# A change to a kernel

A Trainium2 kernel in Tile. Each change is traced through the code before it is run; then its result is given, and at the end why.

## The inputs

From the reference program:

~~~python
D_MODEL = 1024
BATCH = 1
SEQ = 512
DEPTH = 1
NSA_HEADS = 16
NSA_KV_GROUPS = 2
NSA_HEADS_PER_GROUP = NSA_HEADS // NSA_KV_GROUPS
NSA_HEAD_DIM = 64
CMP_BLOCK = 32
CMP_STRIDE = 16
CMP_HIDDEN = 256
SLC_BLOCK = 64
SLC_TOPN = 16
WINDOW = 512
Q_BLOCK = 128
ROPE_THETA = 500000.0
ROPE_DIM = NSA_HEAD_DIM // 4
FORCED_SCORE = 1.0e4
RET_HEADS = 8
RET_KEY_DIM = 64
RET_VAL_DIM = 128
RET_CHUNK = 128
RET_ROPE_THETA = 10000.0
D_FF = 2816
EPS = 1e-6
GN_EPS = 1e-5
NEG_INF = -1e30
NSA_Q_W = NSA_HEADS * NSA_HEAD_DIM
NSA_KV_W = NSA_KV_GROUPS * NSA_HEAD_DIM
NSA_GATE_W = 3 * NSA_HEADS
RET_QK_W = RET_HEADS * RET_KEY_DIM
RET_V_W = RET_HEADS * RET_VAL_DIM
IN_WIDTHS = (NSA_Q_W, NSA_KV_W, NSA_KV_W, NSA_KV_W, NSA_KV_W, NSA_KV_W, NSA_KV_W,
             NSA_GATE_W, RET_QK_W, RET_QK_W, RET_V_W, RET_V_W, 2 * D_MODEL)
D_IN = sum(IN_WIDTHS)
kernel_name = "hybrid_nsa_retention_macaron"
_drawn_inputs = setup_inputs
def setup_inputs(seed: int = 0) -> dict:
    key = jax.random.key(seed)
    ks = jax.random.split(key, 24)
    f32 = jnp.float32
    def w(k, shape, fan_in):
        return jax.random.normal(k, shape, f32) * (fan_in ** -0.5)
    def gain(k, shape):
        return 1.0 + 0.02 * jax.random.normal(k, shape, f32)
    L = DEPTH
    return {
        "x": jax.random.normal(ks[0], (BATCH, SEQ, D_MODEL), f32),
        "ffn1_norm": gain(ks[1], (L, D_MODEL)),
        "ffn1_w_gate": w(ks[2], (L, D_MODEL, D_FF), D_MODEL),
        "ffn1_w_up": w(ks[3], (L, D_MODEL, D_FF), D_MODEL),
        "ffn1_w_down": w(ks[4], (L, D_FF, D_MODEL), D_FF),
        "mix_norm": gain(ks[5], (L, D_MODEL)),
        "w_in": w(ks[6], (L, D_MODEL, D_IN), D_MODEL),
        "cmp_pos_emb": 0.1 * jax.random.normal(ks[7], (L, CMP_BLOCK, NSA_HEAD_DIM), f32),
        "cmp_k_w1": w(ks[8], (L, CMP_BLOCK * NSA_HEAD_DIM, CMP_HIDDEN), CMP_BLOCK * NSA_HEAD_DIM),
        "cmp_k_w2": w(ks[9], (L, CMP_HIDDEN, NSA_HEAD_DIM), CMP_HIDDEN),
        "cmp_v_w1": w(ks[10], (L, CMP_BLOCK * NSA_HEAD_DIM, CMP_HIDDEN), CMP_BLOCK * NSA_HEAD_DIM),
        "cmp_v_w2": w(ks[11], (L, CMP_HIDDEN, NSA_HEAD_DIM), CMP_HIDDEN),
        "ret_gn_gain": gain(ks[12], (L, RET_HEADS, RET_VAL_DIM)),
        "w_branch_nsa": w(ks[13], (L, NSA_Q_W, D_MODEL), NSA_Q_W),
        "w_branch_ret": w(ks[14], (L, RET_V_W, D_MODEL), RET_V_W),
        "w_out": w(ks[15], (L, D_MODEL, D_MODEL), D_MODEL),
        "ffn2_norm": gain(ks[16], (L, D_MODEL)),
        "ffn2_w_gate": w(ks[17], (L, D_MODEL, D_FF), D_MODEL),
        "ffn2_w_up": w(ks[18], (L, D_MODEL, D_FF), D_MODEL),
        "ffn2_w_down": w(ks[19], (L, D_FF, D_MODEL), D_FF),
        "final_norm": gain(ks[20], (D_MODEL,)),
    }
def setup_inputs(seed=0):
    import zlib
    import numpy as np
    out = dict(_drawn_inputs(seed))
    spreads = {}
    factors = {'ffn1_norm': 5.488,
     'mix_norm': 4.097,
     'cmp_pos_emb': 46.688,
     'ret_gn_gain': 23.187,
     'ffn2_norm': 20.517,
     'final_norm': 25.781}
    for name, (base, spread) in spreads.items():
        noise = np.random.default_rng([zlib.crc32(name.encode()), seed]).standard_normal(out[name].shape)
        drawn = base * np.exp(spread * noise) if base else spread * noise
        out[name] = __import__('jax').numpy.asarray(drawn.astype(out[name].dtype))
    for name, factor in factors.items():
        out[name] = (out[name] * factor).astype(out[name].dtype)
    return out
~~~

## The kernel

This version passes the check below. Parts that the changes do not touch are left out, as marked.

~~~python
import numpy as np
from contextlib import ExitStack
import concourse.bass as bass
import concourse.tile as tile
from concourse import mybir
from concourse.masks import make_identity
from concourse._compat import with_exitstack
F32 = mybir.dt.float32
F32R = mybir.dt.float32r
AF = mybir.ActivationFunctionType
ALU = mybir.AluOpType
AX = mybir.AxisListType
PSUM = bass.MemoryType.PSUM
W1, W2, W3 = 1, .6, .6
D = 1024
S = 512
NT = 4
ND = 8
DFF = 2816
NF = 22
EPS = 1e-6
GN_EPS = 1e-5
C_Q, C_KC, C_KW, C_QR, C_KR, C_VR, C_GR, C_GA, C_GB = 0, 1024, 1536, 1840, 2352, 2864, 3888, 4912, 5936
class Layer:
    def __init__(self, ctx, tc, a, out):
        self.ctx, self.tc, self.nc, self.a, self.out = ctx, tc, tc.nc, a, out
    def split(self, hi, lo, src, he="act", le="dve"):
        nc = self.nc
        if he == "act":
            nc.scalar.activation(hi, src, AF.Copy)
        elif he == "pool":
            nc.gpsimd.tensor_scalar(hi, src, 1.0, 1.0, op0=ALU.mult, op1=ALU.mult)
        else:
            nc.vector.tensor_copy(hi, src)
        eng = nc.vector if le == "dve" else nc.gpsimd
        eng.tensor_tensor(lo, src, hi.bitcast(F32), op=ALU.subtract)
    def wgroup(self, nk, W, parts, he="act", le="dve", ring=None, rb=None):
        nc = self.nc
        ring, rb = ring or self.ring, rb or self.rb
        raw = ring.tile([128, nk, W], F32, name="raw", bufs=rb[0])
        for off, ap in parts:
            w = ap.shape[-1]
            nc.sync.dma_start(out=raw[:, :, off:off + w], in_=ap)
        hi = ring.tile([128, nk, W], F32R, name="whi", bufs=rb[1])
        lo = ring.tile([128, nk, W], F32R, name="wlo", bufs=rb[2])
        self.split(hi, lo, raw, he, le)
        return hi, lo
    def mm3(self, ps, ah, al, bh, bl, start, stop):
        mm = self.nc.tensor.matmul
        mm(ps, ah, bh, start=start, stop=False)
        mm(ps, ah, bl, start=False, stop=False)
        mm(ps, al, bh, start=False, stop=stop)
    def dense_T(self, pool, c0s, nk, xh, xl, he="act", le="dve"):
        W = sum(n for _, n in c0s)
        kg = max(1, self.gw // W)
        ps = [pool.tile([128, 512], F32, name="mm") for _ in range(W // 128)]
        for k0 in range(0, nk, kg):
            n = min(kg, nk - k0)
            parts, off = [], 0
            for (src, c0), cn in c0s:
                parts.append((off, src[k0 * 128:(k0 + n) * 128, c0:c0 + cn].rearrange("(k p) c -> p k c", p=128)))
                off += cn
            hi, lo = self.wgroup(n, W, parts, he, le)
            for kk in range(n):
                k = k0 + kk
                for t in range(W // 128):
                    ts = slice(t * 128, t * 128 + 128)
                    self.mm3(ps[t], hi[:, kk, ts], lo[:, kk, ts], xh[k], xl[k], k == 0, k == nk - 1)
                yield 0.0054 * W
        return ps
    def dense_N(self, pool, w, c0, W, nk, xh, xl, he="act", le="dve"):
        kg = max(1, self.gw // W)
        per = 512 // W if W in (256, 512) else 1
        ps = [pool.tile([128, 512], F32, name="mm") for _ in range(NT // per)]
# ... lines 75 to 86 left out
    def run(gen):
        while True:
            try:
                next(gen)
            except StopIteration as e:
                return e.value
    def pull(self):
        while self.bg:
            try:
                return next(self.bg[0])
            except StopIteration:
                self.bg.pop(0)
        return None
    def need(self, there):
        while not there():
            assert self.pull() is not None
    def weave(self, main, bg, drain=False, scale=1.0):
        self.bg = bg
        credit = 0.0
        for amount in main:
            credit += amount * scale
            while credit > 0:
                c = self.pull()
                if c is None:
                    break
                credit -= c
        while drain and self.pull() is not None:
            pass
    def norm_prep(self, pool, gname, nat=False):
        nc = self.nc
        g = self.gains[gname]
        xh, xl = [], []
        ss = self.tmp.tile([128, S], F32, name="ss", bufs=1)
        for k in range(ND):
            h = self.xt.tile([128, S], F32R, name="xh", bufs=8)
            l = self.xt.tile([128, S], F32R, name="xl", bufs=8)
            nc.scalar.activation(h, self.xT[k], AF.Copy, scale=g[:, k:k + 1])
            nc.vector.scalar_tensor_tensor(l, self.xT[k], g[:, k:k + 1], h.bitcast(F32), op0=ALU.mult, op1=ALU.subtract)
            xh.append(h)
            xl.append(l)
            if k == 0:
                nc.scalar.activation(ss, self.xT[k], AF.Square)
            else:
                sq = self.tmp.tile([128, S], F32, name="sq", bufs=2)
                nc.scalar.activation(sq, self.xT[k], AF.Square)
                nc.gpsimd.tensor_tensor(ss, ss, sq, op=ALU.add)
        self.ss = ss
        return xh, xl
    def rstd(self, pool):
        nc = self.nc
        ss = self.ss
        ps = pool.tile([128, S], F32, name="mm")
        for t in range(NT):
            nc.tensor.matmul(ps[:, 2 * t:2 * t + 2], ss[:, t * 128:t * 128 + 128], self.ones[:, 0:2], start=t == 0, stop=t == NT - 1)
        sd = self.small.tile([128, NT], F32, name="sd", bufs=2)
        nc.scalar.activation(sd, ps[:, 0:2 * NT].rearrange("p (t o) -> p t o", o=2)[:, :, 0], AF.Sqrt, bias=self.eps, scale=1.0 / D)
        rn = self.small.tile([128, NT], F32, name="rn", bufs=2)
        nc.vector.reciprocal(rn, sd)
        ps2 = pool.tile([128, S], F32, name="mm")
        for t in range(NT):
            dg = self.small.tile([128, 128], F32, name="dg", bufs=2)
            nc.vector.tensor_scalar(dg, self.ident, rn[:, t:t + 1], None, op0=ALU.mult)
            nc.tensor.matmul(ps2[:, t * 128:t * 128 + 128], self.ones, dg, start=t == 0, stop=t == NT - 1)
        R = self.tmp.tile([128, S], F32, name="R", bufs=1)
        nc.scalar.activation(R, ps2, AF.Copy)
        return rn, R
    def ffn_act(self, pool, apool, wg, wu, xh, xl):
        nc = self.nc
        ah, al = [], []
        R = None
        for c in range(NF // 2):
            ps = self.run(self.dense_T(pool, [((wg, c * 256), 256), ((wu, c * 256), 256)], ND, xh, xl))
            if R is None:
                _, R = self.rstd(pool)
            for u in range(2):
                gt = apool.tile([128, S], F32, name="gt", bufs=2)
                nc.vector.tensor_tensor(gt, ps[u], R, op=ALU.mult)
                sg = apool.tile([128, S], F32, name="sg", bufs=2)
                nc.scalar.activation(sg, gt, AF.Silu)
                wr = apool.tile([128, S], F32, name="wr", bufs=2)
                nc.gpsimd.tensor_tensor(wr, sg, R, op=ALU.mult)
                av = apool.tile([128, S], F32, name="av", bufs=2)
                nc.vector.tensor_tensor(av, ps[2 + u], wr, op=ALU.mult)
                h = apool.tile([128, S], F32R, name="ah", bufs=NF)
                l = apool.tile([128, S], F32R, name="al", bufs=NF)
# ... lines 172 to 175 left out
    def ffn1(self):
        nc, a = self.nc, self.a
        with self.tc.tile_pool(name="ps1", bufs=8, space=PSUM, reuse_waits="tile") as pool, self.tc.tile_pool(name="ring1", bufs=1, reuse_waits="tile") as self.ring, self.tc.tile_pool(name="act1", bufs=1, reuse_waits="tile") as apool:
            self.rb, self.gw = (3, 2, 2), 1024
            for k in range(ND):
                self.xT.append(self.res.tile([128, S], F32, name="xT", bufs=8))
            for k in range(ND):
                ps = pool.tile([128, S], F32, name="mm")
# ... lines 184 to 193 left out
    def rope16(self, q, t_cc, t_ss, H, rows=128):
        nc = self.nc
        A = self.small.tile([128, 8, 16], F32, name="rA", bufs=3)[0:rows, 0:H, :]
        B = self.small.tile([128, 8, 16], F32, name="rB", bufs=3)[0:rows, 0:H, :]
        cc = t_cc.unsqueeze(1).broadcast_to([rows, H, 16])
        s1 = t_ss[:, 0:8].unsqueeze(1).broadcast_to([rows, H, 8])
        s2 = t_ss[:, 8:16].unsqueeze(1).broadcast_to([rows, H, 8])
        nc.vector.tensor_tensor(A, q[:, :, 0:16], cc, op=ALU.mult)
        nc.vector.tensor_tensor(B[:, :, 0:8], q[:, :, 8:16], s1, op=ALU.mult)
        nc.vector.tensor_tensor(B[:, :, 8:16], q[:, :, 0:8], s2, op=ALU.mult)
        nc.vector.tensor_tensor(q[:, :, 0:16], A, B, op=ALU.add)
    def transp4(self, pool, tag, srcs, dst, eng="act"):
        nc = self.nc
        ps = pool.tile([128, S], F32, name="tt", tag=tag)
        for t in range(NT):
            nc.tensor.matmul(ps[:, t * 128:t * 128 + 128], srcs[t], self.identR, start=t == 0, stop=t == NT - 1)
        if eng == "act":
            nc.scalar.activation(dst, ps, AF.Copy)
        else:
            nc.vector.tensor_copy(dst, ps)
    def kv_natural(self, pool, ps, rn, c0, W):
        nc = self.nc
        out = []
        for t in range(NT):
            o = self.st.tile([128, W], F32, name=f"kvn{c0}", bufs=4)
            nc.scalar.activation(o, ps[t][:, c0:c0 + W], AF.Copy, scale=rn[:, t:t + 1])
            out.append(o)
        return out
    def dup_natural(self, ps, rn):
        out = []
        for t in range(NT):
            o = self.m.tile([128, 4, 2, 64], F32, name="dup", tag="m", bufs=self.NM)
            src = ps[t][:, 0:256].rearrange("p (g d) -> p g d", d=64).unsqueeze(2).broadcast_to([128, 4, 2, 64])
            self.nc.scalar.activation(o, src, AF.Copy, scale=rn[:, t:t + 1])
            out.append(o)
        return out
    def heads_T(self, pool, nat, br):
        nc = self.nc
        hh, ll = [], []
        for t in range(NT):
            k = nat[t].rearrange("p (g d) -> p g d", g=2)
            self.rope16(k, self.nsa_cc[:, t, :], self.nsa_ss[:, t, :], 2)
            hl = self.m.tile([128, 2, 2, 2, 64], F32R, name="khl", tag="m", bufs=self.NM)
            h, l = hl[:, 0], hl[:, 1]
            kb = k.unsqueeze(2).broadcast_to([128, 2, 2, 64])
            nc.scalar.activation(h, kb, AF.Copy)
            nc.vector.tensor_tensor(l, kb, h.bitcast(F32), op=ALU.subtract)
            hh.append(h)
            ll.append(l)
            yield 0.5
        yield 1.5
        for g in range(2):
            th = self.m.tile([128, S], F32R, name="kTh", tag="m", bufs=self.NM)
            tl = self.m.tile([128, S], F32R, name="kTl", tag="m", bufs=self.NM)
            self.transp4(pool, "mm", [hh[t][:, g].rearrange("p a d -> p (a d)") for t in range(NT)], th)
            self.transp4(pool, "mm", [ll[t][:, g].rearrange("p a d -> p (a d)") for t in range(NT)], tl, "dve")
            self.kT[br, g] = (th, tl)
            yield 1.5
    def heads_V(self, nat, br):
        nc = self.nc
        v = self.m.tile([128, NT, 128], F32R, name="v0", tag="m", bufs=self.NM), self.m.tile([128, NT, 128], F32R, name="v1", tag="m", bufs=self.NM)
        for t in range(NT):
            for g in range(2):
                src = nat[t][:, g * 64:g * 64 + 64]
                nc.scalar.activation(v[g][:, t, 0:64], src, AF.Copy)
                nc.vector.tensor_tensor(v[g][:, t, 64:128], src, v[g][:, t, 0:64].bitcast(F32), op=ALU.subtract)
        for g in range(2):
            self.V[br, g] = v[g]
    def compress(self, pool, dup, which):
        nc, a = self.nc, self.a
        w1, w2 = a[f"cmp_{which}_w1"][0], a[f"cmp_{which}_w2"][0]
        mt = lambda shape, dt, name: self.m.tile(shape, dt, name=name, tag="m", bufs=self.NM)
        blk = [mt([128, 8, 2, 31], F32, "blk") for _ in range(2)]
        for g in range(2):
            ps = pool.tile([128, S], F32, name="mm")
            for t in range(NT):
                nc.tensor.transpose(ps[:, t * 128:t * 128 + 128], dup[t][:, g].rearrange("p a d -> p (a d)"), self.ident)
            TT = mt([128, S], F32, "TT")
# ... lines 272 to 279 left out
        for kh in range(2):
# ... lines 281 to 285 left out
        hk = self.st.tile([128, 2, 2, 32], F32, name="hk", bufs=1)
        nc.gpsimd.memset(hk, 0.0)
        ps = pool.tile([128, S], F32, name="mm")
# ... lines 289 to 294 left out
        hn = self.st.tile([62, 256], F32, name="hn", bufs=1)
        nc.scalar.activation(hn, ps[0:62, 0:256], AF.Gelu_apprx_tanh)
        ps = pool.tile([128, S], F32, name="mm")
# ... lines 298 to 301 left out
        w2r = self.st.tile([128, 2, 64], F32, name="w2r", bufs=1)
        nc.gpsimd.dma_start(out=w2r, in_=w2.rearrange("(k p) c -> p k c", p=128))
        w2h = self.st.tile([128, 2, 64], F32R, name="w2h", bufs=1)
        w2l = self.st.tile([128, 2, 64], F32R, name="w2l", bufs=1)
        self.split(w2h, w2l, w2r)
        yield 2.0
        if which == "k":
            hh = self.st.tile([128, 2, 64], F32R, name="hkh", bufs=1)
            hl = self.st.tile([128, 2, 64], F32R, name="hkl", bufs=1)
            self.split(hh, hl, hk.rearrange("p m g n -> p m (g n)"))
            ps = pool.tile([128, S], F32, name="mm")
            for m in range(2):
                self.mm3(ps[0:64, 0:64], hh[:, m], hl[:, m], w2h[:, m], w2l[:, m], m == 0, m == 1)
            kc = self.st.tile([64, 1, 64], F32, name="kc", bufs=1)
            nc.scalar.activation(kc[:, 0], ps[0:64, 0:64], AF.Copy)
            self.rope16(kc, self.cmp_cc, self.cmp_ss, 1, 64)
            h = self.st.tile([64, 2, 64], F32R, name="kch", bufs=1)
            l = self.st.tile([64, 2, 64], F32R, name="kcl", bufs=1)
# ... lines 320 to 324 left out
            for i, x in enumerate((h, l)):
                ps = pool.tile([128, S], F32, name="mm")
                nc.tensor.matmul(ps[:, 0:64], x.rearrange("p a d -> p (a d)"), self.identR[0:64, 0:64], start=True, stop=True)
                o = self.qs.tile([128, 2, 32], F32R, name=f"kcT{i}", bufs=1)
                nc.scalar.activation(o, ps[:, 0:64].rearrange("p (g n) -> p g n", g=2), AF.Copy)
                self.kcT.append(o)
        else:
            self.vcB = []
            for g in range(2):
                hb = self.st.tile([128, 2, 4, 32], F32, name="hb", bufs=2)
                nc.vector.tensor_copy(hb, hk[:, :, g].unsqueeze(2).broadcast_to([128, 2, 4, 32]))
                hh = self.st.tile([128, 2, 128], F32R, name="hvh", bufs=2)
                hl = self.st.tile([128, 2, 128], F32R, name="hvl", bufs=2)
                self.split(hh, hl, hb.rearrange("p m b n -> p m (b n)"))
                ps = pool.tile([128, S], F32, name="mm")
                for m in range(2):
                    self.mm3(ps[:, 0:64], hh[:, m], hl[:, m], w2h[:, m], w2l[:, m], m == 0, m == 1)
                vb = self.qs.tile([128, 4, 128], F32R, name=f"vcB{g}", bufs=1)
# ... lines 343 to 347 left out
    def q_quarter(self, pool, rn8, c, xh, xl, he="act", le="dve"):
        nc = self.nc
        ps = yield from self.dense_N(pool, self.a["w_in"][0], C_Q + c * 256, 256, ND, xh, xl, he, le)
        hl = []
        for t in range(NT):
            q = self.qs.tile([128, 4, 64], F32, name="qn", bufs=2)
            nc.scalar.activation(q.rearrange("p h d -> p (h d)"), ps[t], AF.Copy, scale=rn8[:, t:t + 1])
            self.rope16(q, self.nsa_cc[:, t, :], self.nsa_ss[:, t, :], 4)
            x = self.qs.tile([128, 4, 128], F32R, name="qhl", bufs=4)
# ... lines 357 to 360 left out
    def q_finish(self, tpool, tag, c):
        for h in range(4):
            qt = self.m.tile([128, S], F32R, name="qT", tag="m", bufs=self.NM)
            self.transp4(tpool, tag, [x[:, h] for x in self.qhl[c]], qt, "act" if h % 2 else "dve")
            self.qT[c * 4 + h] = qt
            yield 0.3
    def cmp_scores(self, g):
# ... lines 368 to 370 left out
        for i in range(NT):
            ps = self.psS.tile([128, 8, 32], F32, name="s")
# ... lines 373 to 376 left out
            sc = self.qs.tile([128, 8, 32], F32, name="sc", bufs=4)
# ... lines 378 to 380 left out
            mx = self.small.tile([128, 8], F32, name="cmx", bufs=2)
# ... lines 382 to 385 left out
            sm = self.small.tile([128, 8], F32, name="csm", bufs=2)
            nc.vector.tensor_reduce(sm, sc, op=ALU.add, axis=AX.X)
            nc.vector.tensor_scalar(sm, sm, 1e-20, None, op0=ALU.max)
            rc = self.small.tile([128, 8], F32, name="crc", bufs=2)
# ... lines 390 to 397 left out
        for b in range(2):
            ps = self.psS.tile([128, S], F32, name="t", tag="s")
            for i in range(NT):
                nc.tensor.transpose(ps[:, i * 128:i * 128 + 128], pcs[i][:, b * 4:b * 4 + 4].rearrange("p h n -> p (h n)"), self.ident)
            h = self.m.tile([128, S], F32R, name="pch", tag="m", bufs=self.NM)
            l = self.m.tile([128, S], F32R, name="pcl", tag="m", bufs=self.NM)
            self.split(h, l, ps)
            self.pcT.append((h, l))
            yield 1.0
    def scores(self, u):
# ... lines 408 to 410 left out
        self.need(lambda: h in self.qT)
        qs = self.qT[h][:, i * 128:i * 128 + 128]
        P = self.pp.tile([128, 2, S if i > 1 else 256], F32, name="P" + str(i // 2), bufs=2)
        nm = self.small.tile([128, 2], F32, name="nm", bufs=4)
        sm = self.small.tile([128, 2], F32, name="sm", bufs=4)
        for br in range(2):
            ps = self.psS.tile([128, S], F32, name="s")
            kh, kl = self.kT[br, g]
            nc.tensor.matmul(ps[:, 0:w], qs, kh[:, 0:w], start=True, stop=False)
            nc.tensor.matmul(ps[:, 0:w], qs, kl[:, 0:w], start=False, stop=False)
            nc.tensor.matmul(ps[:, w - 128:w], self.identR, self.diagR, start=False, stop=True)
            nc.vector.tensor_reduce(nm[:, br:br + 1], ps[:, 0:w], op=ALU.max, axis=AX.X, negate=True)
            nc.scalar.activation(P[:, br, 0:w], ps[:, 0:w], AF.Exp, bias=nm[:, br:br + 1], accum_out=sm[:, br:br + 1])
        nc.vector.tensor_scalar(sm, sm, 1e-20, None, op0=ALU.max)
        rc = self.small.tile([128, 2], F32, name="rc", bufs=4)
        nc.vector.reciprocal(rc, sm)
        for br in range(2):
            gate = self.sg[:, i, h * 3 + 1 + br:h * 3 + 2 + br]
            nc.gpsimd.tensor_scalar(P[:, br, 0:w], P[:, br, 0:w], rc[:, br:br + 1], gate, op0=ALU.mult, op1=ALU.mult)
        return P
    def values(self, u, P):
# ... lines 432 to 435 left out
        if i % 2 == 0:
            self.PT = [[self.pt.tile([128, nj, 256], F32R, name=n + str(half), bufs=2) for n in ("pth", "ptl")] for _ in range(2)]
        PT = self.PT
        c = slice((i % 2) * 128, (i % 2) * 128 + 128)
        for br in range(2):
            ps = self.psS.tile([128, S], F32, name="t", tag="s")
# ... lines 442 to 447 left out
        if half == 0:
            self.o = self.psO.tile([128, S], F32, name="o")
        o = self.o
        for br in range(2):
# ... lines 452 to 464 left out
        if h % 2 == 0:
            self.O = self.m.tile([128, S], F32, name="O", tag="m", bufs=self.NM)
# ... lines 467 to 469 left out
        if h % 2 == 1:
            oh = self.m.tile([128, S], F32R, name="Oh", tag="m", bufs=self.NM)
            ol = self.m.tile([128, S], F32R, name="Ol", tag="m", bufs=self.NM)
            self.split(oh, ol, self.O, "pool", "pool")
            self.oT.append((oh, ol))
    def attention(self):
        units = [(h, i) for h in range(16) for i in range(NT)]
        queue = []
        self.Y = 0.3
        for u in units + [None] * 2:
            if u:
                queue.append((u, self.scores(u)))
                yield self.Y
            if u in ((0, 1), (8, 2)):
                yield from self.cmp_scores(u[0] // 8)
            if len(queue) > 2 or not u:
                yield from self.values(*queue.pop(0))
                yield self.Y
    def ret_proj(self, pool, sc, c, xh, xl, he="act", le="dve"):
        nc = self.nc
        ps = yield from self.dense_N(pool, self.a["w_in"][0], C_QR + c * 256, 256, ND, xh, xl, he, le)
        for t0 in range(0, NT, 2):
            o = self.qs.tile([128, 2, 256], F32, name="rsp", bufs=2)
            for t in range(2):
                nc.scalar.activation(o[:, t], ps[t0 + t], AF.Copy, scale=sc[:, t0 + t:t0 + t + 1])
            nc.scalar.dma_start(out=self.rdram[c, :, t0:t0 + 2, :], in_=o)
    def rope64(self, x):
        nc = self.nc
        for t in range(NT):
            A = self.r1.tile([128, 4, 64], F32, name="roA", bufs=2)
            B = self.r1.tile([128, 4, 64], F32, name="roB", bufs=2)
            bt = lambda s: s[:, t].unsqueeze(1).broadcast_to([128, 4, s.shape[-1]])
            nc.vector.tensor_tensor(A, x[:, t], bt(self.ret_cc), op=ALU.mult)
            nc.gpsimd.tensor_tensor(B[:, :, 0:32], x[:, t, :, 32:64], bt(self.ret_ss[:, :, 0:32]), op=ALU.mult)
            nc.gpsimd.tensor_tensor(B[:, :, 32:64], x[:, t, :, 0:32], bt(self.ret_ss[:, :, 32:64]), op=ALU.mult)
            nc.vector.tensor_tensor(x[:, t], A, B, op=ALU.add)
    def ret_batch(self, b):
        nc = self.nc
        x = {}
        for n, c in (("q", b), ("k", 2 + b)):
            x[n] = self.r1.tile([128, NT, 4, 64], F32, name="r" + n, bufs=1)
            nc.gpsimd.dma_start(out=x[n].rearrange("p t h d -> p t (h d)"), in_=self.rdram[c])
            self.rope64(x[n])
            yield 6.0
        for hh in range(4):
            yield from self.ret_stage(b * 4 + hh, x["q"][:, :, hh], x["k"][:, :, hh])
    def ret_stage(self, h, q, k):
        nc = self.nc
        dec = self.r1.tile([128, S], F32, name="dec", bufs=2)
        nc.gpsimd.dma_start(out=dec, in_=self.a["c_decay"][h])
        v = self.m.tile([128, NT, 128], F32, name="rv", tag="m", bufs=self.NM)
        nc.gpsimd.dma_start(out=v, in_=self.rdram[4 + h // 2, :, :, h % 2 * 128:h % 2 * 128 + 128])
        mu = self.small.tile([128, NT], F32, name="mu", bufs=2)
# ... lines 523 to 525 left out
        vh = self.r1.tile([128, NT, 128], F32R, name="rvh", bufs=2)
        vl = self.r1.tile([128, NT, 128], F32R, name="rvl", bufs=2)
        self.split(vh, vl, v, "act", "pool")
        st = [self.r1.tile([128, NT, 2, 64], F32R, name=n, bufs=1) for n in ("rqh", "rql", "rkk")]
# ... lines 530 to 535 left out
        T = []
        for i in range(3):
            tt = self.r1.tile([128, S], F32R, name="rT" + str(i), bufs=2)
# ... lines 539 to 544 left out
    def ret_head(self, h, dec, T, vh, vl):
        nc = self.nc
        o = self.psO.tile([128, S], F32, name="ro")
        si = self.m.tile([128, S], F32, name="silu", tag="m", bufs=self.NM)
        nc.sync.dma_start(out=si, in_=self.gdram[h])
        for j in range(NT):
            w = S - 128 * j
            ps = self.psR.tile([128, S], F32, name="ra")
            kk = T[2][:, j * 128:j * 128 + 128]
            nc.tensor.matmul(ps[:, 0:w], kk, T[0][:, j * 128:], start=True, stop=False)
            nc.tensor.matmul(ps[:, 0:w], kk, T[1][:, j * 128:], start=False, stop=True)
            sd = self.r1.tile([128, S], F32, name="rsd", bufs=2)[:, 0:w]
            nc.vector.tensor_tensor(sd, ps[:, 0:w], dec[:, 0:w], op=ALU.mult)
            sh = self.r1.tile([128, S], F32R, name="rsh", bufs=2)[:, 0:w]
            sl = self.r1.tile([128, S], F32R, name="rsl", bufs=2)[:, 0:w]
            self.split(sh, sl, sd, "act", "pool" if j % 2 else "dve")
            if j:
                self.mm3(o[:, (j - 1) * 128:], vh[:, j - 1], vl[:, j - 1], *pv, j == 1, False)
            pv = sh, sl
            yield 1.8
        self.mm3(o[:, 384:], vh[:, 3], vl[:, 3], *pv, False, True)
        sq = self.tmp.tile([128, S], F32, name="sq", bufs=2)
        nc.scalar.activation(sq, o, AF.Square)
        yield 1.0
        ps = self.psR.tile([128, S], F32, name="ra")
        nc.tensor.matmul(ps, self.ones, sq, start=True, stop=True)
        sd = self.tmp.tile([128, S], F32, name="sq", bufs=2)
        nc.scalar.activation(sd, ps, AF.Sqrt, bias=self.gneps, scale=1.0 / 128)
        r = self.r1.tile([128, S], F32, name="rrec", bufs=2)
        nc.vector.reciprocal(r, sd)
        nc.vector.scalar_tensor_tensor(r, o, self.gng[:, h:h + 1], r, op0=ALU.mult, op1=ALU.mult)
        nc.gpsimd.tensor_tensor(r, r, si, op=ALU.mult)
        rh = self.m.tile([128, S], F32R, name="rh", tag="m", bufs=self.NM)
        rl = self.m.tile([128, S], F32R, name="rl", tag="m", bufs=self.NM)
        self.split(rh, rl, r, "act", "dve")
        self.rT.append((rh, rl))
        yield 2.0
    def gate(self, pool, c0, func, c, xh, xl):
        nc = self.nc
        ps = yield from self.dense_T(pool, [((self.a["w_in"][0], c0 + c * 512), 512)], ND, xh, xl)
        r = []
        for t in range(4):
            g = self.m.tile([128, S], F32, name="gate", tag="m", bufs=self.NM)
            nc.vector.tensor_tensor(g, ps[t], self.R, op=ALU.mult)
            nc.scalar.activation(g, g, func)
            r.append(g)
        return r
    def silu_spill(self, pool, c, xh, xl, he, le):
        nc = self.nc
        ps = yield from self.dense_T(pool, [((self.a["w_in"][0], C_GR + c * 256), 256)], ND, xh, xl, he, le)
        for t in range(2):
            o = self.qs.tile([128, S], F32, name="gsp", tag="rsp", bufs=2)
            nc.vector.tensor_tensor(o, ps[t], self.R, op=ALU.mult)
            nc.scalar.activation(o, o, AF.Silu)
            nc.scalar.dma_start(out=self.gdram[c * 2 + t], in_=o)
    def mix(self):
        nc, a, tc = self.nc, self.a, self.tc
        w_in = a["w_in"][0]
        dram = self.ctx.enter_context(tc.tile_pool(name="dram", bufs=1, space=bass.MemoryType.DRAM))
        self.rdram = dram.tile([8, 128, NT, 256], F32, name="rdram")
        self.gdram = dram.tile([8, 128, S], F32, name="gdram")
        xdram = dram.tile([ND, 128, S], F32, name="xdram")
        self.kT, self.V, self.qT, self.qhl, self.oT, self.rT, self.silu = {}, {}, {}, {}, [], [], []
        self.NM = 38
        tp = tc.tile_pool
        xh, xl = self.norm_prep(None, "mix_norm")
        for k in range(ND):
            nc.gpsimd.dma_start(out=xdram[k], in_=self.xT[k])
        self.res.release()
        with tp(name="ring3", bufs=1, reuse_waits="tile") as self.ring, tp(name="m", bufs=1, reuse_waits="tile") as self.m, tp(name="mc", bufs=1, reuse_waits="tile") as self.mc:
            self.rb, self.gw = (4, 3, 3), 512
            self.mix_consts()
            with tp(name="qs", bufs=1, reuse_waits="tile") as self.qs:
                with tp(name="st", bufs=1, reuse_waits="tile") as self.st, tp(name="ps3", bufs=8, space=PSUM, reuse_waits="tile") as pool:
                    psA = self.run(self.dense_N(pool, w_in, C_KC, 512, ND, xh, xl))
                    rn, self.R = self.rstd(pool)
                    rn8 = self.small.tile([128, NT], F32, name="rn8", bufs=1)
                    nc.vector.tensor_scalar(rn8, rn, 0.125, None, op0=ALU.mult)
                    dup = self.dup_natural(psA, rn)
                    natA = self.kv_natural(pool, psA, rn, 256, 256)
                    natB = []
                    self.sg = self.qs.tile([128, NT, 48], F32, name="sgn", bufs=1)
                    def part_b():
                        psB = yield from self.dense_N(pool, w_in, C_KW, 304, ND, xh, xl)
                        natB.extend(self.kv_natural(pool, psB, rn, 0, 256))
                        for t in range(NT):
                            nc.scalar.activation(self.sg[:, t, :], psB[t][:, 256:304], AF.Sigmoid, scale=rn[:, t:t + 1])
                    def prepare():
                        yield from self.compress(pool, [n[:, 0:2] for n in dup], "k")
                        yield from self.compress(pool, [n[:, 2:4] for n in dup], "v")
                        yield from self.heads_T(pool, [n[:, 0:128] for n in natA], 0)
                        self.heads_V([n[:, 128:256] for n in natA], 0)
                        yield 3.0
                        yield from self.heads_T(pool, [n[:, 0:128] for n in natB], 1)
                        self.heads_V([n[:, 128:256] for n in natB], 1)
                        yield 3.0
                    def q(c):
                        return self.q_quarter(pool, rn8, c, xh, xl, "act", "pool")
                    def g(c):
                        return self.silu_spill(pool, c, xh, xl, "act", "pool")
                    bg = [part_b(), q(0), g(0), self.q_finish(pool, "mm", 0), q(1), g(1), self.q_finish(pool, "mm", 1), g(2), g(3)]
                    self.weave(prepare(), bg, True, W1)
                with tp(name="psS", bufs=5, space=PSUM, reuse_waits="tile") as self.psS, \
                        tp(name="psO", bufs=1, space=PSUM, reuse_waits="tile") as self.psO, tp(name="psM", bufs=2, space=PSUM, reuse_waits="tile") as pool, \
                        tp(name="pt", bufs=1, reuse_waits="tile") as self.pt, tp(name="pp", bufs=1, reuse_waits="tile") as self.pp:
                    def q(c):
                        return self.q_quarter(pool, rn8, c, xh, xl, "pool", "pool")
                    def r(c):
                        return self.ret_proj(pool, rn8 if c < 2 else rn, c, xh, xl, "pool", "pool")
                    bg = [q(2), self.q_finish(self.psS, "s", 2), q(3), self.q_finish(self.psS, "s", 3), *[r(c) for c in range(8)]]
                    self.weave(self.attention(), bg, True, W2)
            self.r1 = tc.alloc_tile_pool(name="r1", bufs=1, reuse_waits="tile")
            with tp(name="psM4", bufs=4, space=PSUM, reuse_waits="tile") as pool, \
                    tp(name="psR", bufs=2, space=PSUM, reuse_waits="tile") as self.psR, tp(name="psO4", bufs=2, space=PSUM, reuse_waits="tile") as self.psO:
                oh, ol = [o[0] for o in self.oT], [o[1] for o in self.oT]
                mixed, gr = [], []
                def nsa(c):
                    ga = yield from self.gate(pool, C_GA, AF.Sigmoid, c, xh, xl)
                    ps = yield from self.dense_T(pool, [((a["w_branch_nsa"][0], c * 512), 512)], ND, oh, ol)
                    for t in range(4):
                        nc.vector.tensor_tensor(ga[t], ga[t], ps[t], op=ALU.mult)
                        mixed.append(ga[t])
                def ret_gate(c):
                    gr.extend((yield from self.gate(pool, C_GB, AF.Sigmoid, c, xh, xl)))
                self.ret_next = None
                def retention():
                    yield from self.ret_batch(0)
                    yield from self.ret_batch(1)
                    yield from self.ret_head(*self.ret_next)
                bg = [nsa(0), nsa(1), ret_gate(0), ret_gate(1)]
                self.weave(retention(), bg, True, W3)
                self.r1.release()
                self.res = tc.alloc_tile_pool(name="res2", bufs=1, side="right", reuse_waits="tile")
                self.xT = []
                for k in range(ND):
                    x = self.res.tile([128, S], F32, name="xT", bufs=8)
                    nc.gpsimd.dma_start(out=x, in_=xdram[k])
                    self.xT.append(x)
                rh, rl = [o[0] for o in self.rT], [o[1] for o in self.rT]
                mh, ml = [], []
                for c in range(2):
                    ps = self.run(self.dense_T(pool, [((a["w_branch_ret"][0], c * 512), 512)], ND, rh, rl))
                    for t in range(4):
                        k = c * 4 + t
                        nc.vector.tensor_tensor(gr[k], gr[k], ps[t], op=ALU.mult)
                        nc.gpsimd.tensor_tensor(gr[k], gr[k], mixed[k], op=ALU.add)
                        h = self.m.tile([128, S], F32R, name="mh", tag="m", bufs=self.NM)
                        l = self.m.tile([128, S], F32R, name="ml", tag="m", bufs=self.NM)
                        self.split(h, l, gr[k])
                        mh.append(h)
                        ml.append(l)
                for c in range(2):
                    ps = self.run(self.dense_T(pool, [((a["w_out"][0], c * 512), 512)], ND, mh, ml))
                    for t in range(4):
                        nc.vector.tensor_tensor(self.xT[c * 4 + t], self.xT[c * 4 + t], ps[t], op=ALU.add)
    def mix_consts(self):
        nc, a = self.nc, self.a
        def load(name, shape, src):
            t = self.mc.tile(shape, F32, name=name, bufs=1)
            nc.gpsimd.dma_start(out=t, in_=src)
            return t
        self.identR = self.mc.tile([128, 128], F32R, name="identR", bufs=1)
        nc.vector.tensor_copy(self.identR, self.ident)
        diag = load("diag", [128, 128], a["c_diag"])
        self.diagR = self.mc.tile([128, 128], F32R, name="diagR", bufs=1)
        nc.vector.tensor_copy(self.diagR, diag)
        self.nsa_cc = load("nsa_cc", [128, NT, 16], a["c_nsa_cc"])
        self.nsa_ss = load("nsa_ss", [128, NT, 16], a["c_nsa_ss"])
        self.ret_cc = load("ret_cc", [128, NT, 64], a["c_ret_cc"])
        self.ret_ss = load("ret_ss", [128, NT, 64], a["c_ret_ss"])
        self.cmp_cc = load("cmp_cc", [64, 16], a["c_cmp_cc"])
        self.cmp_ss = load("cmp_ss", [64, 16], a["c_cmp_ss"])
        self.cmp_add = load("cmp_add", [128, NT, 32], a["c_cmp_add"])
        self.cmp_mul = load("cmp_mul", [128, NT, 32], a["c_cmp_mul"])
        self.bmask = load("bmask", [128, 4], a["c_bmask"])
        self.posT = load("posT", [128, 16], a["cmp_pos_emb"][0].rearrange("(k t) d -> (t d) k", t=2))
        self.gng = load("gng", [128, 8], a["ret_gn_gain"][0].rearrange("h d -> d h"))
        self.gneps = self.mc.tile([128, 1], F32, name="gneps", bufs=1)
        nc.vector.memset(self.gneps, GN_EPS)
    def ffn2(self):
        nc, a = self.nc, self.a
        with self.tc.tile_pool(name="ps2", bufs=8, space=PSUM, reuse_waits="tile") as pool, self.tc.tile_pool(name="ring2", bufs=1, reuse_waits="tile") as self.ring, self.tc.tile_pool(name="act2", bufs=1, reuse_waits="tile") as apool:
# ... lines 727 to 729 left out
            xn = [[self.xt.tile([128, S], F32, name="xn", tag="xh", bufs=8) for _ in range(2)] for _ in range(NT)]
            for t in range(NT):
                for c in range(2):
                    ps = pool.tile([128, S], F32, name="mm")
# ... lines 734 to 736 left out
            fin = apool.tile([128, D], F32, name="fin", bufs=1)
            nc.sync.dma_start(out=fin, in_=a["final_norm"].rearrange("(o d) -> o d", o=1).broadcast_to([128, D]))
            sums = self.small.tile([128, NT, 2], F32, name="sums", bufs=1)
            for c in range(2):
                ps = self.run(self.dense_N(pool, a["ffn2_w_down"][0], c * 512, 512, NF, ah, al))
                for t in range(NT):
                    x = xn[t][c]
                    nc.vector.scalar_tensor_tensor(x, ps[t], 0.5, x, op0=ALU.mult, op1=ALU.add)
                    sq = self.tmp.tile([128, S], F32, name="sq", bufs=2)
                    nc.scalar.activation(sq, x, AF.Square, accum_out=sums[:, t, c:c + 1])
            for t in range(NT):
                ms = self.small.tile([128, 1], F32, name="ms", bufs=2)
                nc.vector.tensor_tensor(ms, sums[:, t, 0:1], sums[:, t, 1:2], op=ALU.add)
                sd = self.small.tile([128, 1], F32, name="sd1", bufs=2)
                nc.scalar.activation(sd, ms, AF.Sqrt, bias=self.eps, scale=1.0 / D)
                rr = self.small.tile([128, 1], F32, name="rr", bufs=2)
                nc.vector.reciprocal(rr, sd)
                for c in range(2):
                    cs = slice(c * 512, c * 512 + 512)
                    o = self.xt.tile([128, S], F32, name="o", tag="xl", bufs=8)
                    nc.vector.scalar_tensor_tensor(o, xn[t][c], rr, fin[:, cs], op0=ALU.mult, op1=ALU.mult)
                    nc.sync.dma_start(out=self.out[0, t * 128:t * 128 + 128, cs], in_=o)
    def setup(self):
        tc, nc, a, ctx = self.tc, self.nc, self.a, self.ctx
        self.const = ctx.enter_context(tc.tile_pool(name="const", bufs=1))
        self.small = ctx.enter_context(tc.tile_pool(name="small", bufs=2))
        self.res = tc.alloc_tile_pool(name="res1", bufs=1, side="right")
        self.xt = ctx.enter_context(tc.tile_pool(name="xt", bufs=1))
        self.tmp = ctx.enter_context(tc.tile_pool(name="tmp", bufs=1))
        self.xT = []
        self.xin = []
        for t in range(NT):
            xi = [self.xt.tile([128, S], F32, name="xin", tag="xh", bufs=8) for _ in range(2)]
# ... lines 770 to 772 left out
        self.ident = self.const.tile([128, 128], F32, name="ident")
        make_identity(nc, self.ident)
        self.ones = self.const.tile([128, 128], F32, name="ones")
        nc.vector.memset(self.ones, 1.0)
        self.eps = self.const.tile([128, 1], F32, name="eps")
        nc.vector.memset(self.eps, EPS)
        self.gains = {}
        for n in ("ffn1_norm", "mix_norm", "ffn2_norm"):
            g = self.const.tile([128, ND], F32, name=n)
# ... lines 782 to 784 left out
def layer_kernel(ctx: ExitStack, tc: tile.TileContext, a: dict, out: bass.AP):
    k = Layer(ctx, tc, a, out)
    k.setup()
    k.ffn1()
    k.mix()
    k.ffn2()
    k.res.release()
def constants():
    f = np.float32
    def rope(pos, rot, theta):
        half = rot // 2
        fr = f(theta) ** (-(np.arange(half, dtype=f) * f(2.0) / f(rot)))
        ang = pos.astype(f)[:, None] * fr.astype(f)[None, :]
        c, s = np.cos(ang.astype(np.float64)), np.sin(ang.astype(np.float64))
        return np.concatenate([c, c], 1).astype(f), np.concatenate([-s, s], 1).astype(f)
    def tok(x):
        return np.ascontiguousarray(x.reshape(NT, 128, -1).transpose(1, 0, 2))
# ... lines 802 to 807 left out
    cc, ss = rope(np.tile(np.arange(32) * 16 + 31, 2), 16, 500000.0)
# ... lines 809 to 820 left out
_INS = ["x", "ffn1_norm", "ffn1_w_gate", "ffn1_w_up", "ffn1_w_down", "mix_norm", "w_in", "cmp_pos_emb",
        "cmp_k_w1", "cmp_k_w2", "cmp_v_w1", "cmp_v_w2", "ret_gn_gain", "w_branch_nsa", "w_branch_ret", "w_out",
        "ffn2_norm", "ffn2_w_gate", "ffn2_w_up", "ffn2_w_down", "final_norm"]
def kernel(**inputs):
# ... lines 825 to 831 left out
    for n, v in given.items():
        v = np.ascontiguousarray(v)
        arrays[f"in_{n}_dram"] = v
        aps[n] = nc.dram_tensor(f"in_{n}_dram", v.shape, mybir.dt.from_np(v.dtype), kind="ExternalInput").ap()
    out = nc.dram_tensor("out_0_dram", (1, S, D), F32, kind="ExternalOutput").ap()
# ... lines 837 to 841 left out
~~~

## The check

Each version is built for the chip and then run in the instruction-level simulator with its race detector on. The run must end, and the outputs must be finite and agree with the reference within bounds. A version can fail by a data race, a semaphore race, a deadlock, NaN or inf, wrong values, a read of memory that it has not written, or a refusal by the build. The simulator fills memory that was never written with NaN and refuses most reads of bytes that still belong to an earlier tile. Tile gives a tile its slot at its first write; tiles of one tag take their slots in the order in which the code first writes them, while other ready work may be reordered; a deadlock over slots is found when the kernel is built.

## Change 1, to the kernel above

~~~diff
--- before.py
+++ after.py
@@ -243,11 +243,8 @@
             yield 0.5
         yield 1.5
         for g in range(2):
-            th = self.m.tile([128, S], F32R, name="kTh", tag="m", bufs=self.NM)
-            tl = self.m.tile([128, S], F32R, name="kTl", tag="m", bufs=self.NM)
-            self.transp4(pool, "mm", [hh[t][:, g].rearrange("p a d -> p (a d)") for t in range(NT)], th)
-            self.transp4(pool, "mm", [ll[t][:, g].rearrange("p a d -> p (a d)") for t in range(NT)], tl, "dve")
-            self.kT[br, g] = (th, tl)
+            self.transp4(pool, "mm", [hh[t][:, g].rearrange("p a d -> p (a d)") for t in range(NT)], self.kT[g][0][:, br])
+            self.transp4(pool, "mm", [ll[t][:, g].rearrange("p a d -> p (a d)") for t in range(NT)], self.kT[g][1][:, br], "dve")
             yield 1.5
     def heads_V(self, nat, br):
         nc = self.nc
@@ -413,14 +410,24 @@
         P = self.pp.tile([128, 2, S if i > 1 else 256], F32, name="P" + str(i // 2), bufs=2)
         nm = self.small.tile([128, 2], F32, name="nm", bufs=4)
         sm = self.small.tile([128, 2], F32, name="sm", bufs=4)
+        kh, kl = self.kT[g]
+        if i < 2:
+            ps = self.psS.tile([128, S], F32, name="s")
+            both = ps[:, 0:2 * w].rearrange("p (b k) -> p b k", b=2)
+            nc.tensor.matmul(both, qs, kh[:, :, 0:w], start=True, stop=False)
+            nc.tensor.matmul(both, qs, kl[:, :, 0:w], start=False, stop=True)
+            sc = [both[:, br] for br in range(2)]
+        else:
+            sc = []
+            for br in range(2):
+                ps = self.psS.tile([128, S], F32, name="s")
+                nc.tensor.matmul(ps[:, 0:w], qs, kh[:, br, 0:w], start=True, stop=False)
+                nc.tensor.matmul(ps[:, 0:w], qs, kl[:, br, 0:w], start=False, stop=True)
+                sc.append(ps[:, 0:w])
         for br in range(2):
-            ps = self.psS.tile([128, S], F32, name="s")
-            kh, kl = self.kT[br, g]
-            nc.tensor.matmul(ps[:, 0:w], qs, kh[:, 0:w], start=True, stop=False)
-            nc.tensor.matmul(ps[:, 0:w], qs, kl[:, 0:w], start=False, stop=False)
-            nc.tensor.matmul(ps[:, w - 128:w], self.identR, self.diagR, start=False, stop=True)
-            nc.vector.tensor_reduce(nm[:, br:br + 1], ps[:, 0:w], op=ALU.max, axis=AX.X, negate=True)
-            nc.scalar.activation(P[:, br, 0:w], ps[:, 0:w], AF.Exp, bias=nm[:, br:br + 1], accum_out=sm[:, br:br + 1])
+            pb = P[:, br, 0:w]
+            nc.vector.tensor_tensor_reduce(pb, sc[br], self.causal[:, S - w:], -1.0, 3e38, ALU.add, ALU.min, nm[:, br:br + 1])
+            nc.scalar.activation(pb, pb, AF.Exp, scale=-1.0, bias=nm[:, br:br + 1], accum_out=sm[:, br:br + 1])
         nc.vector.tensor_scalar(sm, sm, 1e-20, None, op0=ALU.max)
         rc = self.small.tile([128, 2], F32, name="rc", bufs=4)
         nc.vector.reciprocal(rc, sm)
@@ -605,7 +612,7 @@
         self.gdram = dram.tile([8, 128, S], F32, name="gdram")
         xdram = dram.tile([ND, 128, S], F32, name="xdram")
         self.kT, self.V, self.qT, self.qhl, self.oT, self.rT, self.silu = {}, {}, {}, {}, [], [], []
-        self.NM = 38
+        self.NM = 30
         tp = tc.tile_pool
         xh, xl = self.norm_prep(None, "mix_norm")
         for k in range(ND):
@@ -629,6 +636,8 @@
                         natB.extend(self.kv_natural(pool, psB, rn, 0, 256))
                         for t in range(NT):
                             nc.scalar.activation(self.sg[:, t, :], psB[t][:, 256:304], AF.Sigmoid, scale=rn[:, t:t + 1])
+                    for g in range(2):
+                        self.kT[g] = [self.qs.tile([128, 2, S], F32R, name=f"kT{g}{x}", bufs=1) for x in "hl"]
                     def prepare():
                         yield from self.compress(pool, [n[:, 0:2] for n in dup], "k")
                         yield from self.compress(pool, [n[:, 2:4] for n in dup], "v")
@@ -653,17 +662,23 @@
                         return self.ret_proj(pool, rn8 if c < 2 else rn, c, xh, xl, "pool", "pool")
                     bg = [q(2), self.q_finish(self.psS, "s", 2), q(3), self.q_finish(self.psS, "s", 3), *[r(c) for c in range(8)]]
                     self.weave(self.attention(), bg, True, W2)
+            self.m3 = tc.alloc_tile_pool(name="m3", bufs=1, reuse_waits="tile")
             self.r1 = tc.alloc_tile_pool(name="r1", bufs=1, reuse_waits="tile")
             with tp(name="psM4", bufs=4, space=PSUM, reuse_waits="tile") as pool, \
                     tp(name="psR", bufs=2, space=PSUM, reuse_waits="tile") as self.psR, tp(name="psO4", bufs=2, space=PSUM, reuse_waits="tile") as self.psO:
                 oh, ol = [o[0] for o in self.oT], [o[1] for o in self.oT]
                 mixed, gr = [], []
                 def nsa(c):
-                    ga = yield from self.gate(pool, C_GA, AF.Sigmoid, c, xh, xl)
                     ps = yield from self.dense_T(pool, [((a["w_branch_nsa"][0], c * 512), 512)], ND, oh, ol)
                     for t in range(4):
-                        nc.vector.tensor_tensor(ga[t], ga[t], ps[t], op=ALU.mult)
-                        mixed.append(ga[t])
+                        x = self.m3.tile([128, S], F32, name="mixed", bufs=8)
+                        nc.scalar.activation(x, ps[t], AF.Copy)
+                        mixed.append(x)
+                def nsa_gate(c):
+                    ga = yield from self.gate(pool, C_GA, AF.Sigmoid, c, xh, xl)
+                    for t in range(4):
+                        x = mixed[c * 4 + t]
+                        nc.gpsimd.tensor_tensor(x, x, ga[t], op=ALU.mult)
                 def ret_gate(c):
                     gr.extend((yield from self.gate(pool, C_GB, AF.Sigmoid, c, xh, xl)))
                 self.ret_next = None
@@ -671,7 +686,7 @@
                     yield from self.ret_batch(0)
                     yield from self.ret_batch(1)
                     yield from self.ret_head(*self.ret_next)
-                bg = [nsa(0), nsa(1), ret_gate(0), ret_gate(1)]
+                bg = [nsa(0), nsa(1), nsa_gate(0), nsa_gate(1), ret_gate(0), ret_gate(1)]
                 self.weave(retention(), bg, True, W3)
                 self.r1.release()
                 self.res = tc.alloc_tile_pool(name="res2", bufs=1, side="right", reuse_waits="tile")
@@ -697,6 +712,7 @@
                     ps = self.run(self.dense_T(pool, [((a["w_out"][0], c * 512), 512)], ND, mh, ml))
                     for t in range(4):
                         nc.vector.tensor_tensor(self.xT[c * 4 + t], self.xT[c * 4 + t], ps[t], op=ALU.add)
+            self.m3.release()
     def mix_consts(self):
         nc, a = self.nc, self.a
         def load(name, shape, src):
@@ -705,9 +721,9 @@
             return t
         self.identR = self.mc.tile([128, 128], F32R, name="identR", bufs=1)
         nc.vector.tensor_copy(self.identR, self.ident)
-        diag = load("diag", [128, 128], a["c_diag"])
-        self.diagR = self.mc.tile([128, 128], F32R, name="diagR", bufs=1)
-        nc.vector.tensor_copy(self.diagR, diag)
+        self.causal = self.mc.tile([128, S], F32, name="causal", bufs=1)
+        nc.gpsimd.memset(self.causal, 0.0)
+        nc.gpsimd.dma_start(out=self.causal[:, S - 128:], in_=a["c_diag"])
         self.nsa_cc = load("nsa_cc", [128, NT, 16], a["c_nsa_cc"])
         self.nsa_ss = load("nsa_ss", [128, NT, 16], a["c_nsa_ss"])
         self.ret_cc = load("ret_cc", [128, NT, 64], a["c_ret_cc"])
~~~

### Trace

1. The hunks, in order.
   - `heads_T`: `kTh`/`kTl` of tag "m" go. The copies land in `self.kT[g][0][:, br]` and `self.kT[g][1][:, br]`.
   - `scores`: for `i < 2` one bank holds both branches. Otherwise there are two banks. The mask moves from a matmul to `tensor_tensor_reduce` with `self.causal`, and Exp runs in place on `P`.
   - `NM`: 38 to 30.
   - `mix`: four `qs` tiles `kT{g}{x}` of [128, 2, 512] F32R.
   - Pool `m3`, eight `mixed` tiles. `nsa` is split into `nsa` and `nsa_gate`, with a new `bg` list and `m3.release()`.
   - `mix_consts`: `diag` and `diagR` go; `causal` [128, 512] comes.

2. `kT`: who writes each byte? `prepare` runs `heads_T(..., 0)` and then `heads_T(..., 1)`. Each call makes two `transp4` copies per g, each into [128, 512] of one br half. Four halves per g are therefore written. `weave(prepare(), bg, True, W1)` exhausts `prepare` before `attention` starts, so both halves precede the first score. The tiles live in `qs`, which encloses the attention block. The part lines left out of `heads_T` show no other user of the old `(br, g)` key, and the printed reader was rewritten to `self.kT[g]`. Closed.

3. Score shapes, with w = 128(i+1) as the removed code's slices imply; the defining lines are left out.
   - i = 0: `both` is columns 0:256, viewed [128, 2, 128]. The moving operand is `kh[:, :, 0:128]`, a [128, 2, 128] view stepping 512.
   - i = 1: 512 columns, exactly one 2 KiB bank and the moving limit of 512.
   - i = 2, 3: w = 384 and 512, with two banks.
   The first matmul has start over the whole output and the second adds, so one group occupies each bank. Two tiles never share a bank. With 5 `psS` buffers, holding two at once is covered, since each is freed by its own reduce without needing a later "s" tile.

4. Does the mask line up? `self.causal[:, S - w:]` has w columns. The last 128 hold `c_diag`, the rest 0.0. For i = 0 it is columns 384:512, all diag; for i = 3 all 512. The removed matmul added diag at `w - 128:w`, the same place. The memset is followed by a DMA into overlapping bytes of one tile, a tracked dependency.

5. Arithmetic: if the arguments read as scale -1.0, initial value 3e38, op0 add, op1 min, then `pb = -(s + mask)` and `nm = min(pb) = -max(s)`. Exp computes `exp(-pb + nm) = exp(s + mask - max)`, the old value. 3e38 lies below the fp32 maximum. A large negative diag becomes a large positive `pb` and gives exp 0. The diagonal key remains, so `sm` is at least about 1. The argument order is not printed anywhere; the values fit only this reading.

6. Legality of that instruction: one input is PSUM and the other SBUF, output and accumulator in SBUF. The Trainium skill's PSUM page allows VectorE at most one tensor input from PSUM, which holds. `P` is fp32, with rows 256 wide for i ≤ 1 and 512 for the rest, and `pb` has w columns of them. In-place Exp then reads and writes identical elements on ScalarE, after a tracked dependency on VectorE.

7. Can 30 "m" slots stall before or during attention? Eight `kT` tiles used to stay held through attention, leaving 30 for everything else. Now 30 remain with no `kT`. Attention yields are unchanged, so its tile order is the same. Before `heads_T` the pool really shrinks: 4 `dup`, 2 `blk`, `TT` tiles and at most 8 `qT` from two quarters. That is well under 30, although some lines of `compress` are left out.

8. Slots in the retention phase. `oT` holds 16. New `nsa` writes only `m3` (8 tiles, 8 buffers), so releasing `oT` depends on no later "m" tile, even if `rh`/`rl` fill the pool: 16 + 14 = 30 would simply wait for the `nsa` matmuls. Those need `psM4` buffers, freed by the Copy into `mixed`, and ring tiles, which `retention()` does not use. `ga` is freed by the gpsimd multiply.
   Final stage: `rT` 16 + `gr` 8 = 24. At c = 0, t = 0 `mh`/`ml` make 26, then `gr[0]` frees: 25. Next 27 then 26, 28 then 27, 29 then 28. Peak 29 against 30. At c = 1 the `rT` tiles are past their last read. No cycle.

9. Space in attention, in bytes per partition, close enough to add.
   - `xt` 32768; `tmp` 8192; `const` 1120.
   - `small` about 5120 (dg 1024, rA and rB 3072, about 1024 of 32-byte tiles).
   - ring 10 × 2048 = 20480; m 30 × 2048 = 61440.
   - `mc`: 5408 - 1024 + 2048 = 6432.
   - `qs`: 2048 + 8192 + 512 + 4096 + 4096 + 4096 + 768 + 16384 = 40192.
   - `pt` 24576 (taking nj as 2 and 4); `pp` 12288.
   Total 212608. The skill's SBUF page gives about 208 KiB usable. It fits by 384 bytes on the printed tiles; the old total was 211584. Left-out lines could hold further tiles, so this is the tightest margin.

10. Space in the retention phase: 32768 + 8192 + 1120 + 5120 + 20480 + 61440 + 6432 = 135552. Adding `m3` 16384 and `r1` 59392 gives 211328, under the limit. `r1` is released before `res2` (16384) comes. `m3` was allocated before `r1` and is released after it, still inside `m`, so nesting order holds.

11. `mixed` lists: `nsa(0)` and `nsa(1)` precede `nsa_gate` in `bg`, and `pull` drains entry 0 first, so `mixed[c * 4 + t]` exists. GpSimd reads `x` and `ga[t]`, both SBUF; ScalarE does the PSUM evacuation. The product gate × branch is unchanged, and the final add reads `mixed[k]` through a tracked dependency. `self.diagR` has no remaining printed reader.

12. Weighing: no printed line yields a race, a stale read or a slot cycle. The riskiest new access is the in-place `tensor_tensor_reduce`/Exp pair; the sign algebra of step 5 closes it, given the argument order. The remaining doubts are the 384-byte margin and the builder's acceptance of that instruction. The forecast is a pass, with a build refusal as the main alternative.

Verdict before the run: it passes the check (chance of passing: 75 in 100).

### Result

The version passed the check.

## Why change 1 passed

A near version deadlocked:

~~~text
DeadlockException: Deadlock detected!
Tile gate_10335 (needed by I-10336, InstTensorTensor from kernel.py::595) is waiting for a slot of tag 'm' of pool 'm' (bufs=30); all of that tag's slots are held by gate_10169, gate_10172, gate_10175, gate_10178, gate_10329, gate_10332, mixed_8858, mixed_8860, mixed_8862, mixed_8864, mixed_9252, mixed_9254, mixed_9256, mixed_9258, rh_8742, rh_8913, rh_9072, rh_9349, rh_9508, rh_9667, rh_9846, rh_9947, rl_8743, rl_8914, rl_9073, rl_9350, rl_9509, rl_9668, rl_9847, rl_9948.
[cut]
~~~

From that version to this one:

~~~diff
--- before.py
+++ after.py
@@ -663,4 +663,5 @@
                     bg = [q(2), self.q_finish(self.psS, "s", 2), q(3), self.q_finish(self.psS, "s", 3), *[r(c) for c in range(8)]]
                     self.weave(self.attention(), bg, True, W2)
+            self.m3 = tc.alloc_tile_pool(name="m3", bufs=1, reuse_waits="tile")
             self.r1 = tc.alloc_tile_pool(name="r1", bufs=1, reuse_waits="tile")
             with tp(name="psM4", bufs=4, space=PSUM, reuse_waits="tile") as pool, \
@@ -671,5 +672,5 @@
                     ps = yield from self.dense_T(pool, [((a["w_branch_nsa"][0], c * 512), 512)], ND, oh, ol)
                     for t in range(4):
-                        x = self.m.tile([128, S], F32, name="mixed", tag="m", bufs=self.NM)
+                        x = self.m3.tile([128, S], F32, name="mixed", bufs=8)
                         nc.scalar.activation(x, ps[t], AF.Copy)
                         mixed.append(x)
@@ -712,4 +713,5 @@
                     for t in range(4):
                         nc.vector.tensor_tensor(self.xT[c * 4 + t], self.xT[c * 4 + t], ps[t], op=ALU.add)
+            self.m3.release()
     def mix_consts(self):
         nc, a = self.nc, self.a
~~~

The easiest place to break is the "m" tag late in retention, after `self.NM` fell from 38 to 30. At that point `rT` holds 8 `rh` and 8 `rl` tiles and `gr` must hold 8 gate tiles until the last stage. That is 24 of 30 slots.

The near version also took its eight `mixed` tiles from that tag: 16 + 8 + 8 = 32 tiles alive together. Its message lists 16 `rh`/`rl`, 8 `mixed` and 6 gates, exactly 30, with `gate_10335` waiting. The waiting and held gates are most likely those of `ret_gate`: four from the first call and two from the second. Their last readers, and those of `rh`, `rl` and `mixed`, stand in the final loops after `self.weave(retention(), bg, True, W3)` and are or need the `w_branch_ret` matmuls, whose four `psM4` tiles come after those of `ret_gate(1)`, two of which still wait to be read into the seventh and eighth gates, so only two of the four can be had; the matmuls of the other two keep `whi` and `wlo` held, three buffers each for eight k, so none of the four sums can finish and no slot can come free before the seventh gate is written.

The line that prevents this is `x = self.m3.tile([128, S], F32, name="mixed", bufs=8)`: eight tiles, eight buffers, outside "m". The final stage then peaks at 29, in the first `w_branch_ret` pass.

The old kernel also kept eight `mixed` tiles in "m", as `ga[t]`, but had 38 slots. The deciding rule, that a slot frees only after the tile's last use, is Tile's: a tile's release waits for all its accessors. The message shows the slots still held. A build deadlock gives no program. The simulator pass settles nothing about the chip.

The trace in hindsight. The forecast was right. Step 8 decided it: 16 `rT` plus 8 `gr`, rising to 29 of 30, with `mixed` in `m3`. It did not say that 32 would be needed without `m3`.

One false figure, in step 9: "`const` 1120" covers `ident`, `ones` and three gains (512 + 512 + 96) but omits `eps`. With Tile's 32-byte padding `const` is 1152, so the printed total is 212640 and the margin, against about 212,800 usable, under 200 bytes, not "384 bytes". Step 10 reuses it: 211360, not 211328. Neither changes the finding. Step 2 speaks of lines left out of `heads_T`, but that function is printed whole, and lines left out could show nothing. Step 5 writes `-max(s)` where the minimum of `pb` is `-max(s + mask)`, the value its next sentence needs.

The result settles the doubts over space and over the builder accepting `tensor_tensor_reduce`. Its argument order in step 5 was a guess that the passing values support. The widths w (step 3) and `nj` (step 9) rested on left-out lines.

To carry over. When a change shrinks a shared tag, count the tiles that must all be alive before any of their last readers is written: here `rT`, `gr` and `mixed` together against `self.NM`.
